# A change to a kernel

A Trainium2 kernel in raw Bass. Each change is traced through the code before it is run; then its result is given, and at the end why.

## The inputs

From the reference program:

~~~python
D_MODEL = 1024
BATCH = 1
SEQ = 1024
DEPTH = 1
GRID_W = 64
NA_HEAD_DIM = 64
NA_WIDTH = D_MODEL // 2
NA_HEADS = NA_WIDTH // NA_HEAD_DIM
NA_WIN_ROWS = 8
NA_WIN_COLS = 16
LRU_WIDTH = D_MODEL // 2
LRU_BLOCKS = 8
LRU_BLOCK_W = LRU_WIDTH // LRU_BLOCKS
LRU_C = 8.0
CONV_W = 4
FNET_WIDTH = D_MODEL // 2
FNET_GROUPS = 4
FNET_GROUP_W = FNET_WIDTH // FNET_GROUPS
N_BRANCH = 3
IN_COLS = 3 * NA_WIDTH + 2 * LRU_WIDTH + FNET_WIDTH
N_EXPERTS = 32
N_EXPERT_GROUPS = 8
EXPERTS_PER_GROUP = N_EXPERTS // N_EXPERT_GROUPS
TOP_K = 2
D_EXPERT = D_MODEL // 2
MOE_BLOCK = 128
EPS = 1e-6
kernel_name = "hybrid_na_rglru_fnet_moe_encoder"
_drawn_inputs = setup_inputs
def setup_inputs(seed: int = 0) -> dict:
    key = jax.random.key(seed)
    ks = jax.random.split(key, 32)
    L, D = DEPTH, D_MODEL
    f32 = jnp.float32
    def nrm(k, shape, fan_in, s=1.0):
        return jax.random.normal(k, shape, f32) * (s * fan_in ** -0.5)
    def small(k, shape, s=0.02):
        return jax.random.normal(k, shape, f32) * s
    u_lam = jax.random.uniform(ks[16], (L, 2, LRU_WIDTH), f32, minval=0.9, maxval=0.999)
    a_lam = u_lam ** (1.0 / LRU_C)
    lru_lambda = jnp.log(a_lam) - jnp.log1p(-a_lam)
    return {
        "x": jax.random.normal(ks[0], (BATCH, SEQ, D), f32),
        "c": jax.random.normal(ks[1], (BATCH, D), f32),
        "ada_w": nrm(ks[2], (L, D, 6 * D), D, 0.5),
        "ada_b": small(ks[3], (L, 6 * D)),
        "norm_mix_g": 1.0 + small(ks[4], (L, D), 0.05),
        "norm_ffn_g": 1.0 + small(ks[5], (L, D), 0.05),
        "w_in": nrm(ks[6], (L, D, IN_COLS), D),
        "w_branch_gate": nrm(ks[7], (L, D, N_BRANCH * D), D),
        "b_branch_gate": small(ks[8], (L, N_BRANCH * D)),
        "na_rpb": small(ks[9], (L, NA_HEADS, 2 * NA_WIN_ROWS - 1, 2 * NA_WIN_COLS - 1), 0.1),
        "lru_conv_w": nrm(ks[10], (L, CONV_W, LRU_WIDTH), CONV_W),
        "lru_conv_b": small(ks[11], (L, LRU_WIDTH)),
        "lru_w_r": nrm(ks[12], (L, 2, LRU_BLOCKS, LRU_BLOCK_W, LRU_BLOCK_W), LRU_BLOCK_W),
        "lru_b_r": small(ks[13], (L, 2, LRU_WIDTH)),
        "lru_w_i": nrm(ks[14], (L, 2, LRU_BLOCKS, LRU_BLOCK_W, LRU_BLOCK_W), LRU_BLOCK_W),
        "lru_b_i": small(ks[15], (L, 2, LRU_WIDTH)),
        "lru_lambda": lru_lambda,
        "w_proj_na": nrm(ks[17], (L, NA_WIDTH, D), NA_WIDTH),
        "w_proj_lru": nrm(ks[18], (L, LRU_WIDTH, D), LRU_WIDTH),
        "w_proj_fnet": nrm(ks[19], (L, FNET_WIDTH, D), FNET_WIDTH),
        "w_out": nrm(ks[20], (L, D, D), D),
        "w_router": nrm(ks[21], (D, N_EXPERTS), D),
        "router_bias": small(ks[22], (N_EXPERTS,), 0.01),
        "w_exp_gate": nrm(ks[23], (L, N_EXPERTS, D, D_EXPERT), D),
        "w_exp_up": nrm(ks[24], (L, N_EXPERTS, D, D_EXPERT), D),
        "w_exp_down": nrm(ks[25], (L, N_EXPERTS, D_EXPERT, D), D_EXPERT),
        "final_g": 1.0 + small(ks[26], (D,), 0.05),
    }
def setup_inputs(seed=0):
    import zlib
    import numpy as np
    out = dict(_drawn_inputs(seed))
    spreads = {}
    factors = {'b_branch_gate': 5.615, 'na_rpb': 7.632, 'lru_b_r': 29.321, 'lru_b_i': 8.0}
    for name, (base, spread) in spreads.items():
        noise = np.random.default_rng([zlib.crc32(name.encode()), seed]).standard_normal(out[name].shape)
        drawn = base * np.exp(spread * noise) if base else spread * noise
        out[name] = __import__('jax').numpy.asarray(drawn.astype(out[name].dtype))
    for name, factor in factors.items():
        out[name] = (out[name] * factor).astype(out[name].dtype)
    return out
~~~

## The kernel

This version passes the check below. Parts that the changes do not touch are left out, as marked.

~~~python
import concourse.bass as bass
from concourse import mybir
from contextlib import ExitStack
import numpy as np
D = 1024
T = 1024
P = 128
TT = T // P
KC = D // P
HALF = 512
GRID_W, ROWS = 64, 16
DH = 64
HEADS = 8
PAIRS = HEADS // 2
# ... lines 15 to 21 stand in the diff
NE, NG, EPG = 32, 8, 4
FE = 512
FC = FE // P
CAP = 32
SHIFT = 5
PAIR = 2 * CAP
# ... lines 28 to 30 left out
QT = D // 4
# ... lines 32 to 41 stand in the diff
    def mark(self, ins):
        ins.then_inc(self.sem, 1)
        self.n += 1
    def sync(self):
        self.eng.wait_ge(self.sem, self.n if self.dyn is None else self.dyn + self.n)
# ... lines 47 to 57 left out
    return EPG * group_at(i % NG) + i // NG
# ... lines 59 to 71 stand in the diff
    ctx = ExitStack()
    with ctx:
        ctx.enter_context(nc.allow_non_contiguous_dma("small parameter vectors are laid channel-major"))
        base = (nc.sbuf_base + 63) // 64 * 64
        def at(name, kb, shape, dt=f32):
            return nc.alloc_sbuf_tensor_at(name, shape, dt, offset=base + int(kb * 1024))
        def sem(name):
            return ctx.enter_context(nc.semaphore(name))
# ... lines 80 to 85 left out
        u_hi = at("u_hi", 0, [P, KC, T], f32r)
        u_lo = at("u_lo", 32, [P, KC, T], f32r)
# ... lines 88 to 107 stand in the diff
        xc = at("xc", 156, [P, T])
# ... lines 109 to 120 left out
        part = at("part", 195, [P, HALF])
# ... lines 122 to 162 left out
        before = at("before", 186, [P, P])
# ... lines 164 to 172 left out
        def small(name, shape, dt=f32):
            n = 1
            for s in shape[1:]:
                n *= s
            t = at(name, cur[0], shape, dt)
            cur[0] += (n * 4 + 31) // 32 * 32 / 1024
            assert base + cur[0] * 1024 <= nc.sbuf_usable_end, name
            return t
        ident = small("ident", [P, P])
        cvec = small("cvec", [P, KC])
        cact = small("cact", [P, KC])
        ms = small("ms", [P, TT])
        rstd = small("rstd", [P, TT])
        mod_b = small("mod_b", [P, 2, KC])
# ... lines 187 to 195 stand in the diff
        lam = small("lam", [P, 2, BC])
        lam_t = small("lam_t", [P, 4, 2, BC])
        decay = small("decay", [P, 2, BC])
# ... lines 199 to 206 left out
        quarter_f = small("quarter_f", [P, 1])
        pair_w = small("pair_w", [P, 2, TT])
        pair_s = small("pair_s", [P, 2, TT], i32)
# ... lines 210 to 216 stand in the diff
        d_y = nc.dram_tensor("d_y", (NPAIR * PAIR, D), f32, kind="Internal").ap()
# ... lines 218 to 224 left out
        mod_read, ld_mod, ada_done, acc_ps, mrow_ready, st_mod = (sem(n) for n in ("mod_read", "ld_mod", "ada_done", "acc_ps", "mrow_ready", "st_mod"))
        xt_ps, xt_full, u_hi_ready, u_lo_even, u_lo_odd = (sem(n) for n in ("xt_ps", "xt_full", "u_hi_ready", "u_lo_even", "u_lo_odd"))
# ... lines 227 to 236 stand in the diff
            "xc_ready", "lru_ps", "lru_read", "lru_free", "lru_sum", "lru_act", "lru_rad", "lru_root", "lru_done"))
        z_ps, z_copied, z_ready, f_ps, f_sin, f_done = (sem(n) for n in ("z_ps", "z_copied", "z_ready", "f_ps", "f_sin", "f_done"))
        ld_pr, pr_split, br_tmp_ready, br_ready = (sem(n) for n in ("ld_pr", "pr_split", "br_tmp_ready", "br_ready"))
        pr_ps, gated = sem("pr_ps"), sem("gated")
# ... lines 241 to 252 left out
        ld_xg, gu_ps, y_ps, st_y = ([sem(f"e_{n}{h}") for h in range(2)] for n in ("ld_xg", "gu_ps", "y_ps", "st_y"))
        xg_ps, xT_ready, silu_ready, act_ready, ht_ps, actT_ready, y_evac = (
            sem("e_" + n) for n in ("xg_ps", "xT", "silu", "act", "ht_ps", "actT", "y_evac"))
# ... lines 256 to 271 left out
                 "d": w_exp_down[0].rearrange("e (a p) n -> e p a n", p=P)}
# ... lines 273 to 294 stand in the diff
        def hold(eng):
# ... lines 296 to 298 left out
        def _(sp):
            def load_job(k, kind, ch):
                if k >= 2:
# ... lines 302 to 308 stand in the diff
            for b in range(4):
# ... lines 310 to 315 left out
            for t in range(TT):
# ... lines 317 to 330 stand in the diff
                    for side in range(2):
                        src = w[0, d].rearrange("(c s) i j -> s i c j", s=2)[side]
                        dst = bd[64 * side:64 * side + 64, (2 * g + d) * BC:(2 * g + d + 1) * BC, 64 * side:64 * side + 64]
                        sp.dma_start(dst, src).then_inc(ld_bd, 16)
            sp.dma_start(chan[:], k_chan).then_inc(ld_chan, 16)
            sp.dma_start(t_nyq[:], k_nyq).then_inc(ld_chan, 16)
# ... lines 337 to 357 stand in the diff
                    sp.dma_start(wo[0][:], wo_v[:, :, HF[0]]).then_inc(ld_wo[0], 16)
# ... lines 359 to 426 left out
        def _(pool):
# ... lines 428 to 438 left out
            def split(k, par, need, wait_half, raw=None):
                pool.wait_ge(ld_w[par], need)
                if wait_half is not None:
                    pool.wait_ge(job_half, wait_half)
                hold(pool)
                raw = w_raw[par] if raw is None else raw
                ch(pool.tensor_copy(w_hi[par][:], raw[:]))
                pool.tensor_tensor(w_lo[par][:], raw[:], w_hi[par][:].bitcast(f32), SUB).then_inc(w_split, 1)
            pool.memset(rpb_pad[:], 0.0).then_inc(rpb_set, 1)
# ... lines 448 to 452 left out
            for n in range(1, 2 * KC, 2):
# ... lines 454 to 479 stand in the diff
                pool.wait_ge(job_evac, 2 * (GATE0 - BC + 1 + cc))
                pool.tensor_tensor(yr, lx[:, 0, cc, :], yr, MUL).then_inc(lru_done, 1)
# ... lines 482 to 537 left out
            for t in range(TT):
                if t >= YBUF:
                    pool.wait_ge(fin_ready_x, t - YBUF + 1)
                for k, y in enumerate((y0, y1)):
                    pool.indirect_dma_start(out=y[t % YBUF][:], out_offset=None, in_=d_y,
# ... lines 543 to 549 stand in the diff
                    b = 2 * v + h
                    pe.wait_ge(ld_ada[b % 3], 16 * (b // 3 + 1))
                    for i in range(KC // 2):
                        kc = h * (KC // 2) + i
                        for j in range(P // QUAD):
                            last = pe.matmul(ps[QUAD * j:QUAD * (j + 1), 2 * v, 0:2 * P], crep[:, kc, :],
# ... lines 556 to 571 left out
            def job_half_mms(k, par, h, need_split, need_evac):
                def gen():
                    if h == 0:
                        pe.wait_ge(w_split, need_split)
                    if need_evac is not None:
                        pe.wait_ge(job_evac, need_evac)
                    n = 0
                    for kc in range(KC):
                        for a, b in ((w_hi, u_hi), (w_hi, u_lo), (w_lo, u_hi)):
                            n += 1
                            ins = pe.matmul(ps[:, 5 + h, :], a[par][:, kc, :], b[:, kc, HF[h]], start=(n == 1), stop=(n == MM))
                            if n == MM:
                                ins.then_inc(job_half, 1)
                            yield
                return gen()
            def run(gen, n=10 ** 9):
                for _ in range(n):
# ... lines 589 to 597 stand in the diff
                if n < 2 * KC:
# ... lines 599 to 644 left out
            for cc in range(BC):
# ... lines 646 to 650 left out
                channel_dft(cc, 1)
# ... lines 652 to 705 stand in the diff
                        if g == 0:
                            pe.wait_ge(job_evac, 2 * (PRO + PER * hp) + 2)
                        transpose_v(g)
                run(fg)
# ... lines 710 to 801 left out
            for i in range(NE):
# ... lines 803 to 806 left out
                with pe.Fori(ends[i - 1] if i else 1, ends[i]) as p:
# ... lines 808 to 821 left out
                    for h in range(2):
                        pe.wait_ge(actT_ready, p * 2 + h)
                        pe.wait_ge(y_evac, p * 2 + h)
                        down(h, i)
# ... lines 826 to 832 stand in the diff
            def squares(t):
                sc.wait_ge(ld_x[t], 16)
                ch(sc.activation(junk[:], xn[:, t, :], ACT.Square, accum_out=ms[:, t:t + 1]))
            def roots(th):
                half = slice(4 * th, 4 * th + 4)
                sc.activation(rstd[:, half], ms[:, half], ACT.Copy).then_inc(ms_ready, 1)
# ... lines 839 to 852 left out
            sc.activation(lam_t[:, 1], lam_t[:, 0], ACT.Exp, scale=-1.0).then_inc(lam_act, 1)
            sc.wait_ge(lam_in, 2)
            sc.activation(lam_t[:, 3], lam_t[:, 2], ACT.Ln).then_inc(lam_act, 1)
# ... lines 856 to 863 stand in the diff
            flat = lambda a: a.rearrange("p a b -> p (a b)")
            def lru_factors(cc, d):
# ... lines 866 to 877 left out
                sc.activation(t_a[:], t_a[:], ACT.Tanh, scale=dec, bias=dec).then_inc(lru_act, 1)
# ... lines 879 to 881 left out
            for k in range(2):
                for h in range(2):
# ... lines 884 to 890 stand in the diff
# ... lines 891 to 893 left out
                for i, bank in enumerate((4, 7)):
                    ins = sc.activation(flat(z[:, 0, 2 * i:2 * i + 2, :]), ps[:, bank, :], ACT.Copy)
                ins.then_inc(z_copied, 1)
# ... lines 897 to 901 left out
                sc.activation(sin_part[:], ps[:, 7, :], ACT.Copy).then_inc(f_sin, 1)
                lru_roots(cc, 1)
                first_evac(k + 1, 1)
# ... lines 905 to 939 stand in the diff
            sc.wait_ge(lru_done, 4)
            sc.wait_ge(f_done, 4)
            for h in range(2):
                sc.wait_ge(st_y[h], 16)
# ... lines 944 to 1007 left out
            for t in range(TT + 1):
# ... lines 1009 to 1012 left out
                if t:
                    m = t - 1
                    sc.wait_ge(fin_ready_x, m + 1)
                    sc.activation(junk2[:], x1[:, m, :], ACT.Square, accum_out=ms2[:, m:m + 1]).then_inc(fin_ms, 1)
                    sc.wait_ge(fin_root, 2 * m + 1)
                    sc.activation(ms2[:, m:m + 1], rstd2[:, m:m + 1], ACT.Sqrt).then_inc(fin_root, 1)
# ... lines 1019 to 1025 stand in the diff
            def normalise(th):
                half = slice(4 * th, 4 * th + 4)
                dve.wait_ge(ms_ready, 2 * th + 1)
                dve.tensor_scalar(rstd[:, half], rstd[:, half], 1.0 / D, EPS, MUL, ADD).then_inc(ms_ready, 1)
# ... lines 1030 to 1080 left out
            ch.mark(dve.tensor_scalar(lru_b[:], lru_b[:], 0.5, None, MUL))
            ch(dve.tensor_scalar(decay2[:], decay[:], -8.0, None, MUL))
# ... lines 1083 to 1097 stand in the diff
                ch(dve.tensor_scalar(o[:], xr, conv_w[:, 2, cc:cc + 1], conv_b[:, cc:cc + 1], MUL, ADD))
                ch(dve.scalar_tensor_tensor(o[:, 2:], xr[:, :T - 2], conv_w[:, 0, cc:cc + 1], o[:, 2:], MUL, ADD))
                ch(dve.scalar_tensor_tensor(o[:, 1:], xr[:, :T - 1], conv_w[:, 1, cc:cc + 1], o[:, 1:], MUL, ADD))
                dve.scalar_tensor_tensor(o[:, :T - 1], xr[:, 1:], conv_w[:, 3, cc:cc + 1], o[:, :T - 1], MUL, ADD).then_inc(xc_ready, 1)
# ... lines 1102 to 1137 left out
            for cc in range(BC):
# ... lines 1139 to 1142 left out
                if cc + 1 < BC:
# ... lines 1144 to 1201 stand in the diff
            for b in range(3):
                if b:
                    dve.wait_ge(pr_ps, 2 * KC * b + PR_PRIME)
# ... lines 1205 to 1335 left out
                ch(dve.tensor_reduce(top, t3("slot"), AX.X, ALU.max))
# ... lines 1337 to 1394 left out
_INS = ["x", "c", "ada_w", "ada_b", "norm_mix_g", "norm_ffn_g", "w_in", "w_branch_gate", "b_branch_gate",
        "na_rpb", "lru_conv_w", "lru_conv_b", "lru_w_r", "lru_b_r", "lru_w_i", "lru_b_i", "lru_lambda",
# ... lines 1397 to 1405 stand in the diff
    pos = 2 * np.pi * (np.outer(t, k) % T) / T
# ... lines 1407 to 1413 stand in the diff
        "k_sin": f(np.sin(pos) / np.sqrt(T)),
        "k_nyq": f(np.broadcast_to(((-1.0) ** j)[:, None] / np.sqrt(T), (P, TT // 2))),
# ... lines 1416 to 1432 left out
~~~

## The check

Each version is built for the chip and then run in the instruction-level simulator with its race detector on. The run must end, and the outputs must be finite and agree with the reference within bounds. A version can fail by a data race, a semaphore race, a deadlock, NaN or inf, wrong values, a read of memory that it has not written, or a refusal by the build. The simulator fills memory that was never written with NaN and refuses most reads of bytes that still belong to an earlier tile. The race detector takes semaphore waits and drains, with what follows from them, as order. Queue order serves between TensorE's matmuls and transposes, except in the row-tile case below; on another engine it does not order a compute instruction's write after an earlier compute instruction's read, whatever the distance. It also counts as data races, when nothing orders them, two engines on one PSUM bank and 32-partition quadrant, reads included; two matmuls from different row tiles of one tiling mode into one bank and quadrant; and two Pool instructions in which different Q7 cores both read or both write the same 16 partitions, the cores being counted from each operand's start partition. A wait on an engine's compute instruction covers its earlier compute instructions. Most reads of SBUF or PSUM bytes last written under another tensor's name are refused, padding included.

## Change 1, to the kernel above

~~~diff
--- before.py
+++ after.py
@@ -15,7 +15,18 @@
 WIN_R, WIN_C = 8, 16
 NREL = 2 * WIN_R - 1
 RELC = 2 * WIN_C - 1
-RPAD = 128
+QR, QC = 8, 16
+KR, KW = 12, 32
+KEYS = KR * KW
+KT = KEYS // P
+CBLK = GRID_W // QC
+UNITS = ROWS // QR * CBLK
+COL0 = (0, 8, 24, 32)
+KIND = (0, 1, 1, 2)
+KINDS = 3
+SETS = ROWS // QR * KINDS
+PADR = NREL + 2 * (QR - 1) - 6
+PADC = 64
 BW = 512
 BC = BW // P
 GROUPS = 4
@@ -32,10 +43,7 @@
 EPS = 1e-6
 NEG = -1e30
 YBUF = 4
-PRIME = 2
 QUAD = 32
-def done(n):
-    return n + 1 + PRIME
 class Chain:
     def __init__(self, eng, sem):
         self.eng, self.sem, self.n, self.dyn = eng, sem, 0, None
@@ -59,13 +67,19 @@
 def matrix_at(i, w):
     m = 3 * i + "gud".index(w)
     return m % RING, 16 * (m // RING + 1)
-def band(r):
-    return min(max(r - WIN_R // 2, 0), ROWS - WIN_R)
+def place(u):
+    hp, r = divmod(u, UNITS)
+    return (hp,) + divmod(r, CBLK)
+def bias_set(u):
+    hp, half, c = place(u)
+    return (hp * 2 + half) * KINDS + KIND[c]
+def last_unit(n):
+    return n // KINDS * CBLK + (0, 2, 3)[n % KINDS]
 def build(nc, x, c, ada_w, ada_b, norm_mix_g, norm_ffn_g, w_in, w_branch_gate, b_branch_gate,
           na_rpb, lru_conv_w, lru_conv_b, lru_w_r, lru_b_r, lru_w_i, lru_b_i, lru_lambda,
           w_proj_na, w_proj_lru, w_proj_fnet, w_out, w_router, router_bias,
           w_exp_gate, w_exp_up, w_exp_down, final_g,
-          k_ident, k_window, k_before, k_chan, k_cos, k_sin, k_nyq, out):
+          k_ident, k_colmask, k_rowmask, k_before, k_chan, k_cos, k_sin, k_nyq, out):
     f32, f32r, i32, bf16 = mybir.dt.float32, mybir.dt.float32r, mybir.dt.int32, mybir.dt.bfloat16
     ALU, ACT, AX = mybir.AluOpType, mybir.ActivationFunctionType, mybir.AxisListType
     ADD, SUB, MUL = ALU.add, ALU.subtract, ALU.mult
@@ -88,20 +102,19 @@
         u_full = [at(f"u_full{i}", kb, [P, HALF]) for i, kb in enumerate((64, 66, 76, 78))]
         y_na = at("y_na", 64, [P, BC, T])
         lx = at("lx", 80, [P, 3, BC, T])
-        qT = at("qT", 128, [P, 2, T])
+        qT = at("qT", 128, [P, 2, 2, CBLK, P])
         kT = at("kT", 136, [P, 2, T])
-        vT = at("vT", 144, [P, T])
-        vtok = at("vtok", 148, [P, 2, 15, P])
-        bias = at("bias", 163, [P, 2, NREL * GRID_W])
-        window = at("window", 170.5, [P, GRID_W])
+        vT = at("vT", 100, [P, CBLK, ROWS, KW])
+        prob = at("prob", 144, [P, 2, 2, KEYS])
+        probT = at("probT", 150, [P, 2, KT, P])
+        vtok = at("vtok", 153, [P, 2, 4 * CBLK, P])
+        bias = at("bias", 195, [P, 3, 2, KEYS])
         w_raw = [at(f"w_raw{i}", 171 + 4 * i, [P, KC, P]) for i in range(2)]
         w_hi = [at(f"w_hi{i}", 179 + 4 * i, [P, KC, P], f32r) for i in range(2)]
         w_lo = [at(f"w_lo{i}", 187 + 4 * i, [P, KC, P], f32r) for i in range(2)]
-        prob = [at(f"prob{i}", 195 + 2 * i, [P, HALF]) for i in range(2)]
-        probT = [at(f"probT{i}", 199 + 2 * i, [P, 4, P]) for i in range(2)]
-        q_bd = [at(f"q_bd{i}", 203 + 0.5 * i, [P, P]) for i in range(2)]
-        o_bd = [at(f"o_bd{i}", 204 + 0.5 * i, [P, P]) for i in range(2)]
-        rpb_pad = at("rpb_pad", 195, [HEADS * NREL, RPAD])
+        rpb_pad = at("rpb_pad", 204, [4 * PADR, 2, PADC])
+        table = at("table", 100, [4 * PADR, KINDS * QC, KW])
+        colmask = at("colmask", 106, [4 * PADR, KINDS * QC, KW])
         t_cos = at("t_cos", 128, [P, TT // 2, HALF])
         t_sin = at("t_sin", 136, [P, TT // 2, HALF])
         bd = at("bd", 148, [P, 16, P])
@@ -187,9 +200,10 @@
         norm_g = small("norm_g", [P, KC])
         modv = small("modv", [P, 2, KC])
         u_scale = small("u_scale", [P, KC])
-        nmax = small("nmax", [P, 2])
-        rsum = small("rsum", [P, 2])
-        rinv = small("rinv", [P, 2])
+        nmax = small("nmax", [P, 2, 2])
+        rsum = small("rsum", [P, 2, 2])
+        rinv = small("rinv", [P, 2, 2])
+        rowmask = small("rowmask", [P, 2, 2 * KR])
         conv_w = small("conv_w", [P, 4, BC])
         conv_b = small("conv_b", [P, BC])
         lru_b = small("lru_b", [P, 4, BC])
@@ -210,7 +224,7 @@
         starts = small("starts", [1, NE + 1], i32)
         zero_i = small("zero_i", [CAP, LIST], i32)
         ps = ctx.enter_context(nc.psum_tensor("ps", [P, 8, HALF], f32))
-        d_rpb = nc.dram_tensor("d_rpb", (HEADS * NREL, RPAD), f32, kind="Internal")
+        d_table = nc.dram_tensor("d_table", (HEADS, KINDS, QC, PADR, KW), f32, kind="Internal")
         d_mod = nc.dram_tensor("d_mod", (4, D), f32, kind="Internal").ap()
         d_u2 = nc.dram_tensor("d_u2", (T, D), f32, kind="Internal").ap()
         d_list = nc.dram_tensor("d_list", (CAP * LIST, 1), i32, kind="Internal").ap()
@@ -227,10 +241,11 @@
         ld_w = [sem(f"ld_w{i}") for i in range(2)]
         w_split, job_half, job_evac = sem("w_split"), sem("job_half"), sem("job_evac")
         vt_ps, vt_evac = sem("vt_ps"), sem("vt_evac")
-        q_staged, s_ps, s_biased, p_ready, pt_ps, pt_ready, o_ps, o_ready, ot_ps, y_ready = (sem("at_" + n) for n in (
-            "q_staged", "s_ps", "s_biased", "p_ready", "pt_ps", "pt_ready", "o_ps", "o_ready", "ot_ps", "y_ready"))
-        rpb_set, rpb_in, rpb_out, bias_ready = (sem(n) for n in ("rpb_set", "rpb_in", "rpb_out", "bias_ready"))
-        ld_bias = sem("ld_bias")
+        s_ps, s_biased, p_exp, p_ready, pt_ps, pt_ready, o_ps, y_ready = (sem("at_" + n) for n in (
+            "s_ps", "s_biased", "p_exp", "p_ready", "pt_ps", "pt_ready", "o_ps", "y_ready"))
+        rpb_set, rpb_in, ld_mask, table_set, st_table, bias_ready = (sem(n) for n in (
+            "rpb_set", "rpb_in", "ld_mask", "table_set", "st_table", "bias_ready"))
+        ld_bias = [sem(f"ld_bias{i}") for i in range(3)]
         bd_zero, ld_bd, ld_chan, ld_dft = sem("bd_zero"), sem("ld_bd"), sem("ld_chan"), sem("ld_dft")
         lam_act, lam_in, decay_ready = (sem(n) for n in ("lam_act", "lam_in", "decay_ready"))
         xc_ready, lru_ps, lru_read, lru_free, lru_sum, lru_act, lru_rad, lru_root, lru_done = (sem(n) for n in (
@@ -273,22 +288,25 @@
         u2_rows = d_u2.rearrange("t (q n) -> (t q) n", q=4)
         u2_d = d_u2.rearrange("(t p) d -> p t d", p=P)
         Q, K, V, XR, YR, FR = range(6)
-        FIRST_JOBS = [(XR, 0), (FR, 0), (XR, 1), (FR, 1), (XR, 2), (FR, 2), (XR, 3), (FR, 3), (V, 0), (YR, 0), (Q, 0), (K, 0)]
-        FILL = [[(kind, hp + 1) for kind in (V, Q, K)] for hp in range(PAIRS - 1)] + [[(YR, ch) for ch in range(1, BC)]]
+        FIRST_JOBS = [(XR, 0), (FR, 0), (XR, 1), (FR, 1), (XR, 2), (FR, 2), (XR, 3), (FR, 3), (V, 0), (YR, 0), (K, 0), (Q, 0)]
+        FILL = [[(kind, hp + 1) for kind in (V, K, Q)] for hp in range(PAIRS - 1)] + [[(YR, ch) for ch in range(1, BC)]]
         PRO, PER = len(FIRST_JOBS), len(FILL[0])
         GATE0 = PRO + PER * PAIRS
         BRANCH = [0, 2 * D, D]
-        VT0 = 6
+        VT0 = 3
         XBANK = [4, 7, 0, 1]
         MM = 24
         HF = [slice(0, HALF), slice(HALF, T)]
-        BACK = [slice(63, None, -1), slice(127, 63, -1)]
-        def finish_unit(n_jobs, i, h):
-            return (MM * (2 * i + h + 1) - 1) // (n_jobs * 2 * MM // ROWS)
+        SHARE = 2 * MM * PER // UNITS
+        SBANK, TBANK, YBANK = (0, 2), (3, 4), 7
+        def finish_at(i, h):
+            u, n = divmod(MM * (2 * i + h + 1) - 1, SHARE)
+            return u, n // (SHARE // 2)
         GATED_PRIME = 4
         GATED_ALL = 6 * KC + GATED_PRIME
         PR_PRIME = 4
-        ATT_ALL = done(PAIRS * ROWS - 1)
+        ATT_ALL = PAIRS * UNITS
+        cells = lambda a: a.rearrange("p (r c) -> p r c", c=GRID_W)
         def half_of(a, half):
             n = a.shape[1] // 2
             return a[:, half * n:(half + 1) * n, :]
@@ -302,7 +320,7 @@
                     sp.wait_ge(w_split, k - 1)
                 cols = slice(kind * BW + ch * P, kind * BW + (ch + 1) * P)
                 sp.dma_start(w_raw[k % 2][:], w_in_v[:, :, cols]).then_inc(ld_w[k % 2], 16)
-            for dst, src in ((cvec[:], c[0].rearrange("(p c) -> p c", c=KC)), (ident[:], k_ident), (window[:], k_window),
+            for dst, src in ((cvec[:], c[0].rearrange("(p c) -> p c", c=KC)), (ident[:], k_ident), (rowmask[:], k_rowmask),
                              (mod_b[:], ada_b[0, :2 * D].rearrange("(v p c) -> p v c", v=2, c=KC)),
                              (norm_g[:], chan_major(norm_mix_g[0]))):
                 sp.dma_start(dst, src).then_inc(ld_const, 16)
@@ -317,14 +335,22 @@
                 sp.dma_start(xn[:, t, :], x_v[:, t, :]).then_inc(ld_x[t], 16)
             load_job(2, *FIRST_JOBS[2])
             sp.wait_ge(rpb_set, 1)
-            sp.dma_start(rpb_pad[:, 48:48 + RELC], na_rpb[0].rearrange("h r c -> (h r) c")).then_inc(rpb_in, 16)
-            sp.wait_ge(rpb_in, 16)
-            sp.dma_start(d_rpb.ap(), rpb_pad[:]).then_inc(rpb_out, 16)
-            def load_bias(hp):
+            for head in range(HEADS):
+                p0 = head % 4 * PADR + 4
+                sp.dma_start(rpb_pad[p0:p0 + NREL, head // 4, QC:QC + RELC], na_rpb[0, head]).then_inc(rpb_in, 16)
+            def store_table(g):
+                sp.wait_ge(table_set, g + 1)
+                for i in range(4):
+                    dst = d_table.ap()[4 * g + i].rearrange("k i r c -> r (k i) c")
+                    sp.dma_start(dst, table[i * PADR:(i + 1) * PADR]).then_inc(st_table, 16)
+            def load_bias(n):
+                if n >= 3:
+                    sp.wait_ge(s_biased, 2 * (last_unit(n - 3) + 1))
+                hp, half, kind = n // SETS, n // KINDS % 2, n % KINDS
                 for side in range(2):
-                    src = bass.AP(d_rpb, ((2 * hp + side) * NREL) * RPAD, [[1, GRID_W], [RPAD, NREL], [1, GRID_W]])
-                    dst = bias[64 * side:64 * side + 64, hp % 2, :].rearrange("p (r c) -> p r c", r=NREL)
-                    sp.dma_start(dst, src).then_inc(ld_bias, 16)
+                    first = (((2 * hp + side) * KINDS + kind) * QC * PADR + 4 * (1 - half)) * KW
+                    src = bass.AP(d_table, first, [[KW, QR], [PADR * KW, QC], [1, KEYS]])
+                    sp.dma_start(bias[:, n % 3, side, :], src).then_inc(ld_bias[n % 3], 16)
             sp.wait_ge(bd_zero, 1)
             for g, w in enumerate((lru_w_r, lru_w_i)):
                 for d in range(2):
@@ -337,21 +363,37 @@
             sp.wait_ge(ada_used, 4)
             sp.dma_start(t_cos[:], k_cos.rearrange("(t p) n -> p t n", p=P)).then_inc(ld_dft, 16)
             sp.dma_start(t_sin[:], k_sin.rearrange("(t p) n -> p t n", p=P)).then_inc(ld_dft, 16)
-            sp.wait_ge(rpb_out, 16)
-            load_bias(0)
-            for k in range(3, PRO):
+            load_job(3, *FIRST_JOBS[3])
+            sp.wait_ge(xt_ps, 2 * KC)
+            sp.dma_start(colmask[:].rearrange("p a b -> p (a b)"), k_colmask.partition_broadcast(4 * PADR)).then_inc(ld_mask, 16)
+            for k in range(4, PRO):
                 load_job(k, *FIRST_JOBS[k])
+                if k < 6:
+                    store_table(k - 4)
+            jobs = [job for pair_jobs in FILL for job in pair_jobs]
+            load_job(PRO, *jobs[0])
+            load_job(PRO + 1, *jobs[1])
+            sp.wait_ge(f_done, 4)
+            for h in range(2):
+                sp.wait_ge(st_y[h], 16)
+            sp.wait_ge(st_table, 16 * HEADS)
+            for n in range(3):
+                load_bias(n)
+            load_job(PRO + 2, *jobs[2])
             for hp in range(PAIRS):
-                for i, job in enumerate(FILL[hp]):
-                    load_job(PRO + PER * hp + i, *job)
-                if hp == PAIRS - 1:
-                    break
-                sp.wait_ge(bias_ready, hp + 1)
-                if hp:
-                    sp.wait_ge(s_biased, done(ROWS * hp - 1))
-                else:
-                    sp.wait_ge(f_done, 4)
-                load_bias(hp + 1)
+                n, i = SETS * hp, PER * (hp + 1)
+                more = hp < PAIRS - 1
+                load_bias(n + 3)
+                if more:
+                    load_job(PRO + i, *jobs[i])
+                load_bias(n + 4)
+                load_bias(n + 5)
+                if more:
+                    load_job(PRO + i + 1, *jobs[i + 1])
+                    load_bias(n + 6)
+                    load_bias(n + 7)
+                    load_job(PRO + i + 2, *jobs[i + 2])
+                    load_bias(n + 8)
             for b in range(3):
                 if b == 2:
                     sp.wait_ge(pr_ps, 2 * KC + PR_PRIME)
@@ -454,26 +496,55 @@
                 kc, th = n % KC, n // KC
                 pool.wait_ge(u_hi_ready, n + 1)
                 pool.tensor_tensor(u_lo[:, kc, HF[th]], u_full[n % 4][:], u_hi[:, kc, HF[th]].bitcast(f32), SUB).then_inc(u_lo_odd, 1)
-            def mask_bias(sl, need):
-                pool.wait_ge(ld_bias, need)
-                b3 = bias[:, sl, :].rearrange("p (r c) -> p r c", c=GRID_W)
-                win = window[:].unsqueeze(1).to_broadcast([P, NREL, GRID_W])
-                pool.tensor_tensor(b3, b3, win, ADD).then_inc(bias_ready, 1)
+            def build_table(g):
+                if g:
+                    pool.wait_ge(st_table, 16 * 4)
+                for kind in range(KINDS):
+                    v = rpb_pad[:, g, QC - 8 * kind:QC - 8 * kind + KW]
+                    shifted = bass.AP(v.tensor, v.offset, [v.ap[0], [1, QC], [1, KW]])
+                    own = slice(kind * QC, (kind + 1) * QC)
+                    ins = pool.tensor_tensor(table[:, own, :], shifted, colmask[:, own, :], ADD)
+                    if kind == KINDS - 1:
+                        ins.then_inc(table_set, 1)
+                    else:
+                        ch.mark(ins)
+            def mask_bias(n):
+                pool.wait_ge(ld_bias[n % 3], 32 * (n // 3 + 1))
+                b3 = bias[:, n % 3].rearrange("p h (r c) -> p (h r) c", c=KW)
+                rows = rowmask[:, n // KINDS % 2, :].unsqueeze(2).to_broadcast([P, 2 * KR, KW])
+                pool.tensor_tensor(b3, b3, rows, ADD).then_inc(bias_ready, 1)
             pool.wait_ge(ld_const, 16 * 5)
             split(2, 0, 32, 2)
-            mask_bias(0, 32)
+            pool.wait_ge(rpb_in, 16 * HEADS)
+            pool.wait_ge(ld_mask, 16)
+            build_table(0)
             pool.wait_ge(zero_set, 1)
             spare = (NPAIR - NE) // 2 * PAIR
             for h in range(2):
                 rows = d_y[NE * PAIR + spare * h:NE * PAIR + spare * (h + 1), :].rearrange("(p k) (a n) -> p (k a) n", p=P, n=2 * P)
                 pool.dma_start(rows, zero_row[:].unsqueeze(1).to_broadcast([P, spare * D // P // (2 * P), 2 * P])).then_inc(st_y[h], 16)
-            for k in range(3, PRO):
+            def split_job(k):
                 split(k, k % 2, 16 * (k // 2 + 1), 2 * k - 2)
+            split_job(3)
+            build_table(1)
+            for k in range(4, PRO):
+                split_job(k)
+            for n in range(3):
+                mask_bias(n)
+            split_job(PRO)
+            split_job(PRO + 1)
             for hp in range(PAIRS):
-                for k in range(PRO + PER * hp, PRO + PER * (hp + 1)):
-                    split(k, k % 2, 16 * (k // 2 + 1), 2 * k - 2)
+                n, k = SETS * hp, PRO + PER * hp
+                mask_bias(n + 3)
+                mask_bias(n + 4)
+                split_job(k + 2)
+                mask_bias(n + 5)
                 if hp < PAIRS - 1:
-                    mask_bias((hp + 1) % 2, hp * 32 + 64)
+                    mask_bias(n + 6)
+                    split_job(k + 3)
+                    mask_bias(n + 7)
+                    mask_bias(n + 8)
+                    split_job(k + 4)
             pool.wait_ge(lru_sum, BC)
             for cc in range(BC - 1):
                 yr = lx[:, 1, cc, :]
@@ -543,7 +614,7 @@
                                             in_offset=bass.IndirectOffsetOnAxis(ap=pair_s[:, k, t:t + 1], axis=0)).then_inc(ld_y[t % YBUF], 16)
         @block.tensor
         def _(pe):
-            for s_, n_ in ((s_ps, PRIME), (pt_ps, PRIME), (o_ps, PRIME), (ot_ps, PRIME), (pr_ps, PR_PRIME), (acc_ps, 1), (gu_ps[1], 1), (y_ps[1], 1), (xg_ps, 1), (ht_ps, 1)):
+            for s_, n_ in ((pr_ps, PR_PRIME), (acc_ps, 1), (gu_ps[1], 1), (y_ps[1], 1), (xg_ps, 1), (ht_ps, 1)):
                 pe.sem_inc(s_, n_)
             def mod_vector(v):
                 for h in range(2):
@@ -589,9 +660,9 @@
                     if next(gen, "end") == "end":
                         return
             def transpose_v(g):
-                for i in range(4 * g, min(4 * g + 4, 15)):
-                    t0 = i * P if i < 8 else (i - 8) * P + GRID_W
-                    last = pe.transpose(ps[:, 1, (i % 4) * P:(i % 4 + 1) * P], vT[:, t0:t0 + P], ident[:])
+                for c in range(CBLK):
+                    src = vT[:, c, 4 * g:4 * g + 4, :].rearrange("p r k -> p (r k)")
+                    last = pe.transpose(ps[:, 1, c * P:(c + 1) * P], src, ident[:])
                 last.then_inc(vt_ps, 1)
             first_job = [job_half_mms(0, 0, h, 1, None) for h in range(2)]
             for n in range(2 * KC + 6):
@@ -652,54 +723,59 @@
                 half_job(2 * cc + 3, 0)
                 position_dft(cc)
                 half_job(2 * cc + 3, 1)
+            def scores(u):
+                hp, half, c = place(u)
+                if c == 0:
+                    pe.wait_ge(job_evac, 2 * (PRO + PER * hp) - 1 + half)
+                pe.wait_ge(s_biased, 2 * u)
+                for h in range(2):
+                    own = slice(DH * h, DH * (h + 1))
+                    keys = cells(kT[own, hp % 2])[:, 4 * half:4 * half + KR, COL0[c]:COL0[c] + KW]
+                    pe.matmul(ps[:, SBANK[h], 0:KEYS], qT[own, hp % 2, half, c, :], keys, start=True, stop=True).then_inc(s_ps, 1)
             pe.wait_ge(lru_read, 2 * BC)
-            for g in range(4):
+            for g in range(3):
                 half_job(2 * BC + 2 + g // 2, g % 2)
                 if g:
                     pe.wait_ge(vt_evac, g)
+                else:
+                    pe.wait_ge(f_done, 4)
                 transpose_v(g)
-            def scores(hp_k, r, u):
-                pe.wait_ge(q_staged, done(u))
-                pe.wait_ge(s_biased, done(u - 1))
-                rs = band(r) * GRID_W
-                rhs = kT[:, hp_k, rs:rs + HALF]
-                pe.matmul(ps[:, 0, :], q_bd[r % 2][:], rhs, start=True, stop=True).then_inc(s_ps, 1)
-            pe.wait_ge(job_evac, 2 * PRO)
-            scores(0, 0, 0)
-            pe.wait_ge(f_done, 4)
+            last_job = job_half_mms(PRO - 1, (PRO - 1) % 2, 1, PRO, 2 * (PRO - 1))
+            run(last_job, MM // 4)
+            pe.wait_ge(vt_evac, 3)
+            transpose_v(3)
+            scores(0)
+            run(last_job)
             def pair(hp):
-                par = hp % 2
-                nxt = (hp + 1) % 2
                 more = hp < PAIRS - 1
-                share = 2 * MM * PER // ROWS
                 def fill():
                     for k in range(PRO + PER * hp, PRO + PER * (hp + 1)):
                         for h in range(2):
                             yield from job_half_mms(k, k % 2, h, k + 1, 2 * k + h - 1)
                 fg = fill()
-                for r in range(ROWS):
-                    u = hp * ROWS + r
-                    if r < ROWS - 1:
-                        scores(par, r + 1, u + 1)
-                    elif more:
-                        scores(nxt, 0, u + 1)
-                    pe.wait_ge(p_ready, done(u))
-                    pe.wait_ge(pt_ready, done(u - 2))
-                    for i in range(4):
-                        last = pe.transpose(ps[:, 2 + 5 * (r % 2), i * P:(i + 1) * P], prob[r % 2][:, i * P:(i + 1) * P], ident[:])
-                    last.then_inc(pt_ps, 1)
-                    run(fg, share // 2)
-                    pe.wait_ge(pt_ready, done(u))
-                    pe.wait_ge(o_ready, done(u - 1))
-                    t0 = band(r) // 2 if band(r) % 2 == 0 else 8 + band(r) // 2
-                    for i in range(4):
-                        rhs = vtok[:, par, t0 + i, :]
-                        last = pe.matmul(ps[:, 3, 0:P], probT[r % 2][:, i, :], rhs, start=(i == 0), stop=(i == 3))
+                for r in range(UNITS):
+                    u = hp * UNITS + r
+                    _, half, c = place(u)
+                    if u + 1 < PAIRS * UNITS:
+                        scores(u + 1)
+                    pe.wait_ge(pt_ready, 2 * u)
+                    for h in range(2):
+                        pe.wait_ge(p_ready, 2 * u + h + 1)
+                        for i in range(KT):
+                            last = pe.transpose(ps[:, TBANK[h], i * P:(i + 1) * P], prob[:, u % 2, h, i * P:(i + 1) * P], ident[:])
+                        last.then_inc(pt_ps, 1)
+                    run(fg, SHARE // 2)
+                    pe.wait_ge(pt_ready, 2 * u + 2)
+                    if u >= 2:
+                        pe.wait_ge(y_ready, u - 1)
+                    cols = slice(u % 2 * P, (u % 2 + 1) * P)
+                    for i in range(KT):
+                        for h in range(2):
+                            own = slice(DH * h, DH * (h + 1))
+                            last = pe.matmul(ps[own, YBANK, cols], vtok[:, hp % 2, (half + i) * CBLK + c, own], probT[:, h, i, :],
+                                             start=(i == 0), stop=(i == KT - 1))
                     last.then_inc(o_ps, 1)
-                    run(fg, share - share // 2)
-                    pe.wait_ge(o_ready, done(u))
-                    pe.wait_ge(y_ready, done(u - 1))
-                    pe.transpose(ps[:, 4, 0:P], o_bd[r % 2][:], ident[:]).then_inc(ot_ps, 1)
+                    run(fg, SHARE - SHARE // 2)
                     if more and VT0 <= r < VT0 + 4:
                         g = r - VT0
                         pe.wait_ge(vt_evac, hp * 4 + 4 + g)
@@ -826,7 +902,7 @@
         @block.scalar
         def _(sc):
             ch = Chain(sc, ch_act)
-            for s_, n_ in ((p_ready, PRIME), (pt_ready, PRIME), (y_ready, PRIME), (silu_ready, 1), (y_evac, 3), (mrow_ready, 1), (st_mod, 16)):
+            for s_, n_ in ((silu_ready, 1), (y_evac, 3), (mrow_ready, 1), (st_mod, 16)):
                 sc.sem_inc(s_, n_)
             sc.wait_ge(ld_const, 16 * 5)
             sc.activation(cact[:], cvec[:], ACT.Silu).then_inc(cact_ready, 1)
@@ -856,8 +932,22 @@
             def evac(k, h, kind, ch, slot):
                 sc.wait_ge(job_half, 2 * k + (h + 1))
                 hold(sc)
-                dst = (qT[:, slot, HF[h]], kT[:, slot, HF[h]], vT[:, HF[h]])[kind] if kind < XR else lx[:, kind - XR, ch, HF[h]]
-                sc.activation(dst, ps[:, 5 + h, :], ACT.Gelu_apprx_tanh if kind == YR else ACT.Copy,
+                src = ps[:, 5 + h, :]
+                if kind == Q:
+                    dst = qT[:, slot, h].rearrange("p c (r i) -> p r c i", i=QC)
+                    src = src.rearrange("p (r c i) -> p r c i", c=CBLK, i=QC)[:, ::-1, :, ::-1]
+                elif kind == K:
+                    dst = kT[:, slot, HF[h]]
+                elif kind == V:
+                    if k < PRO:
+                        sc.wait_ge(st_table, 16 * HEADS)
+                    rows = slice(QR * h, QR * (h + 1))
+                    inner = bass.AP(src.tensor, src.offset + COL0[1], [src.ap[0], [COL0[2] - COL0[1], 2], [GRID_W, QR], [1, KW]])
+                    sc.activation(vT[:, 1:3, rows, :], inner, ACT.Copy)
+                    dst, src = vT[:, ::3, rows, :], src.rearrange("p (r c k) -> p c r k", c=2, k=KW)
+                else:
+                    dst = lx[:, kind - XR, ch, HF[h]]
+                sc.activation(dst, src, ACT.Gelu_apprx_tanh if kind == YR else ACT.Copy,
                               scale=DH ** -0.5 if kind == Q else 1.0).then_inc(job_evac, 1)
             def first_evac(k, h):
                 evac(k, h, *FIRST_JOBS[k], 0)
@@ -884,7 +974,6 @@
                     first_evac(k, h)
             sc.wait_ge(u_lo_even, KC)
             sc.wait_ge(u_lo_odd, KC)
-            sc.wait_ge(rpb_out, 16)
             sc.wait_ge(decay_ready, 1)
             for cc in range(BC):
                 k = 2 * cc + 2
@@ -905,35 +994,35 @@
             for k in range(2 * BC + 2, PRO):
                 for h in range(2):
                     first_evac(k, h)
-            def exps(r, u):
-                sc.wait_ge(s_biased, done(u))
-                sc.wait_ge(o_ready, done(u - 2))
-                sc.activation(prob[r % 2][:], prob[r % 2][:], ACT.Exp, bias=nmax[:, r % 2:r % 2 + 1],
-                              accum_out=rsum[:, r % 2:r % 2 + 1]).then_inc(p_ready, 1)
-            exps(0, 0)
+            def exps(u):
+                for h in range(2):
+                    sc.wait_ge(s_biased, 2 * u + h + 1)
+                    p = prob[:, u % 2, h, :]
+                    sc.activation(p, p, ACT.Exp, bias=nmax[:, u % 2, h:h + 1], accum_out=rsum[:, u % 2, h:h + 1]).then_inc(p_exp, 1)
+            exps(0)
             def pair(hp):
-                nxt = (hp + 1) % 2
-                for r in range(ROWS):
-                    u = hp * ROWS + r
-                    sc.wait_ge(pt_ps, done(u))
-                    sc.wait_ge(o_ps, done(u - 2))
-                    sc.activation(probT[r % 2][:].rearrange("p a b -> p (a b)"), ps[:, 2 + 5 * (r % 2), :], ACT.Copy).then_inc(pt_ready, 1)
-                    if r < ROWS - 1:
-                        exps(r + 1, u + 1)
-                    elif hp < PAIRS - 1:
-                        exps(0, u + 1)
-                    for i in range(PER):
-                        for h in range(2):
-                            if finish_unit(PER, i, h) == r:
-                                evac(PRO + PER * hp + i, h, *FILL[hp][i], nxt)
-                    sc.wait_ge(ot_ps, done(u))
+                for r in range(UNITS):
+                    u = hp * UNITS + r
+                    _, half, c = place(u)
+                    if u:
+                        sc.wait_ge(o_ps, u)
+                    for h in range(2):
+                        sc.wait_ge(pt_ps, 2 * u + h + 1)
+                        sc.activation(probT[:, h].rearrange("p a b -> p (a b)"), ps[:, TBANK[h], 0:KEYS], ACT.Copy).then_inc(pt_ready, 1)
+                    if u + 1 < PAIRS * UNITS:
+                        exps(u + 1)
+                    def finished(part):
+                        for i in range(PER):
+                            for h in range(2):
+                                if finish_at(i, h) == (r, part):
+                                    evac(PRO + PER * hp + i, h, *FILL[hp][i], (hp + 1) % 2)
+                    finished(0)
+                    sc.wait_ge(o_ps, u + 1)
                     hold(sc)
-                    for side in range(2):
-                        sl = slice(64 * side, 64 * side + 64)
-                        dst = y_na[sl, hp, r * GRID_W:(r + 1) * GRID_W]
-                        ins = sc.activation(dst, ps[sl, 4, BACK[side]], ACT.Copy)
-                        if side:
-                            ins.then_inc(y_ready, 1)
+                    src = ps[:, YBANK, u % 2 * P:(u % 2 + 1) * P].rearrange("p (r i) -> p r i", i=QC)[:, ::-1, ::-1]
+                    dst = cells(y_na[:, hp])[:, QR * half:QR * (half + 1), QC * c:QC * (c + 1)]
+                    sc.activation(dst, src, ACT.Copy).then_inc(y_ready, 1)
+                    finished(1)
             for hp in range(PAIRS):
                 pair(hp)
             sc.wait_ge(w_split, GATE0)
@@ -1019,7 +1108,7 @@
         @block.vector
         def _(dve):
             ch = Chain(dve, ch_dve)
-            for s_, n_ in ((s_biased, PRIME), (o_ready, PRIME), (gated, GATED_PRIME), (q_staged, PRIME), (ada_done, 1), (xT_ready, 1), (act_ready, 1), (actT_ready, 1)):
+            for s_, n_ in ((gated, GATED_PRIME), (ada_done, 1), (xT_ready, 1), (act_ready, 1), (actT_ready, 1)):
                 dve.sem_inc(s_, n_)
             dve.wait_ge(cact_ready, 1)
             dve.tensor_copy(crep[:], cact[:].unsqueeze(2).to_broadcast([P, KC, QUAD])).then_inc(crep_ready, 1)
@@ -1083,15 +1172,8 @@
             ch.mark(dve.memset(ones_f[:], 1.0))
             dve.tensor_scalar(decay[:], decay[:], -4.0, None, MUL).then_inc(decay_ready, 1)
             def v_tiles(g, par):
-                n = min(4, 15 - 4 * g)
-                dst = vtok[:, par, 4 * g:4 * g + n, :]
-                dve.tensor_copy(dst, ps[:, 1, 0:n * P].rearrange("p (a b) -> p a b", b=P)).then_inc(vt_evac, 1)
-            def stage_q(r, par):
-                for side in range(2):
-                    sl = slice(64 * side, 64 * side + 64)
-                    ins = dve.tensor_copy(q_bd[r % 2][sl, BACK[side]], qT[sl, par, r * GRID_W:(r + 1) * GRID_W])
-                    if side:
-                        ins.then_inc(q_staged, 1)
+                dst = vtok[:, par, CBLK * g:CBLK * (g + 1), :]
+                dve.tensor_copy(dst, ps[:, 1, :].rearrange("p (a b) -> p a b", b=P)).then_inc(vt_evac, 1)
             def conv(cc):
                 xr, o = lx[:, 0, cc, :], xc
                 dve.wait_ge(job_evac, 4 * cc + 2)
@@ -1144,58 +1226,35 @@
                     conv(cc + 1)
                 spectrum(cc)
                 lru_scan(cc, 1)
-            for h in range(2):
-                dve.wait_ge(st_y[h], 16)
-            ch.mark(dve.memset(q_bd[0][:], 0.0))
-            ch.mark(dve.memset(q_bd[1][:], 0.0))
-            ch.mark(dve.memset(o_bd[0][:], 0.0))
-            ch.mark(dve.memset(o_bd[1][:], 0.0))
+            dve.wait_ge(f_done, 4)
             for g in range(4):
                 dve.wait_ge(vt_ps, g + 1)
                 v_tiles(g, 0)
-            ch.sync()
-            dve.wait_ge(job_evac, 2 * (FIRST_JOBS.index((Q, 0)) + 1))
-            stage_q(0, 0)
-            stage_q(1, 0)
-            dve.wait_ge(bias_ready, 1)
-            def biased(r, u, par):
-                dve.wait_ge(s_ps, done(u))
-                dve.wait_ge(pt_ps, done(u - 2))
-                d0 = (band(r) - r + WIN_R - 1) * GRID_W
-                ch(dve.tensor_tensor(prob[r % 2][:], ps[:, 0, :], bias[:, par, d0:d0 + HALF], ADD))
-                dve.tensor_reduce(nmax[:, r % 2:r % 2 + 1], prob[r % 2][:], AX.X, ALU.max, negate=True).then_inc(s_biased, 1)
-            biased(0, 0, 0)
-            def pair(hp):
-                par = hp % 2
-                nxt = (hp + 1) % 2
-                for r in range(ROWS):
-                    u = hp * ROWS + r
-                    if r < ROWS - 1:
-                        biased(r + 1, u + 1, par)
-                    elif hp < PAIRS - 1:
-                        dve.wait_ge(bias_ready, hp + 2)
-                        biased(0, u + 1, nxt)
-                    if r < ROWS - 2:
-                        stage_q(r + 2, par)
-                    elif hp < PAIRS - 1:
-                        if r == ROWS - 2:
-                            dve.wait_ge(job_evac, 2 * (PRO + PER * hp) + 4)
-                        stage_q(r + 2 - ROWS, nxt)
-                    dve.wait_ge(o_ps, done(u))
-                    dve.wait_ge(p_ready, done(u))
-                    ch(dve.reciprocal(rinv[:, r % 2:r % 2 + 1], rsum[:, r % 2:r % 2 + 1]))
-                    dve.wait_ge(ot_ps, done(u - 2))
-                    for side in range(2):
-                        sl = slice(64 * side, 64 * side + 64)
-                        ins = dve.tensor_scalar(o_bd[r % 2][sl, sl], ps[sl, 3, sl], rinv[sl, r % 2:r % 2 + 1], None, MUL)
-                        if side:
-                            ins.then_inc(o_ready, 1)
+            def softmax(u):
+                dve.wait_ge(bias_ready, bias_set(u) + 1)
+                if u >= 2:
+                    dve.wait_ge(pt_ps, 2 * (u - 1))
+                sl = u % 2
+                for h in range(2):
+                    dve.wait_ge(s_ps, 2 * u + h + 1)
+                    ch.mark(dve.tensor_tensor(prob[:, sl, h, :], ps[:, SBANK[h], 0:KEYS], bias[:, bias_set(u) % 3, h, :], ADD))
+                ch.sync()
+                for h in range(2):
+                    dve.tensor_reduce(nmax[:, sl, h:h + 1], prob[:, sl, h, :], AX.X, ALU.max, negate=True).then_inc(s_biased, 1)
+                for h in range(2):
+                    dve.wait_ge(p_exp, 2 * u + h + 1)
+                    ch(dve.reciprocal(rinv[:, sl, h:h + 1], rsum[:, sl, h:h + 1]))
+                    dve.tensor_scalar(prob[:, sl, h, :], prob[:, sl, h, :], rinv[:, sl, h:h + 1], None, MUL).then_inc(p_ready, 1)
+            softmax(0)
+            for hp in range(PAIRS):
+                for r in range(UNITS):
+                    u = hp * UNITS + r
+                    if u + 1 < PAIRS * UNITS:
+                        softmax(u + 1)
                     if hp < PAIRS - 1 and VT0 <= r < VT0 + 4:
                         g = r - VT0
                         dve.wait_ge(vt_ps, hp * 4 + (g + 5))
-                        v_tiles(g, nxt)
-            for hp in range(PAIRS):
-                pair(hp)
+                        v_tiles(g, (hp + 1) % 2)
             yr = lx[:, 1, BC - 1, :]
             dve.wait_ge(job_evac, 2 * GATE0)
             dve.tensor_tensor(yr, lx[:, 0, BC - 1, :], yr, MUL).then_inc(lru_done, 1)
@@ -1397,9 +1456,12 @@
         "w_proj_na", "w_proj_lru", "w_proj_fnet", "w_out", "w_router", "router_bias",
         "w_exp_gate", "w_exp_up", "w_exp_down", "final_g"]
 def constants():
-    w, cc = np.arange(GRID_W)[:, None], np.arange(GRID_W)[None, :]
-    start = np.clip(w - WIN_C // 2, 0, GRID_W - WIN_C)
-    window = np.where((cc >= start) & (cc < start + WIN_C), 0.0, NEG)
+    i, key = QC - 1 - np.arange(QC)[:, None], np.arange(KW)[None, :]
+    first = [np.maximum(i - WIN_C // 2, 0), i, np.minimum(i + WIN_C // 2, KW - WIN_C)]
+    colmask = np.stack([np.where((key >= f0) & (key < f0 + WIN_C), 0.0, NEG) for f0 in first])
+    r, row = QR - 1 - np.arange(P)[:, None] // QC, np.arange(KR)[None, :]
+    first = [np.maximum(r - WIN_R // 2, 0), np.minimum(r, WIN_R // 2)]
+    rowmask = np.stack([np.tile(np.where((row >= f0) & (row < f0 + WIN_R), 0.0, NEG), (1, 2)) for f0 in first], 1)
     j = np.arange(P)
     chan = 2 * np.pi * (np.outer(j, j) % P) / P
     t, k = np.arange(T // 2), np.concatenate([np.arange(0, HALF, 2), np.arange(1, HALF, 2)])
@@ -1407,7 +1469,8 @@
     f = lambda a: np.ascontiguousarray(a, dtype=np.float32)
     return {
         "k_ident": f(np.eye(P)),
-        "k_window": f(np.concatenate([window[::-1], window[::-1]])),
+        "k_colmask": f(colmask.reshape(-1)),
+        "k_rowmask": f(rowmask),
         "k_before": f(np.triu(np.ones((P, P)), 1)),
         "k_chan": f(np.concatenate([np.cos(chan), np.sin(chan)], 1) / np.sqrt(P)),
         "k_cos": f(np.cos(pos) / np.sqrt(T)),
~~~

### Trace

1. Hunks in order.
- Constants: window rows replaced by 8x16 query blocks and 12x32 key blocks; KEYS=384, KT=3, CBLK=4, UNITS=8, SETS=6, PADR=23. `done` and `band` go; `place`, `bias_set`, `last_unit` come.
- SBUF: qT 128, kT 136, vT 100, prob 144, probT 150, vtok 153, bias 195, rpb_pad 204, table 100, colmask 106 (KiB); nmax, rsum, rinv grow; rowmask is new.
- DRAM `d_table`; semaphores p_exp, ld_mask, table_set, st_table, ld_bias[3].
- Job order K before Q; SHARE=18; banks S 0/2, T 3/4, Y 7.
- SP: rpb loads, table stores, bias loads, job loads.
- Pool: build_table, mask_bias, split order.
- PE: transpose_v, scores, pair. ScalarE: evac, exps, pair. DVE: v_tiles, softmax. Host masks.

2. Space. vT is 4\*16\*32\*4 = 8 KiB, 100..108. table and colmask are 6 KiB each, 100..106 and 106..112. prob is 6 KiB to 150, probT 3 KiB to 153, vtok 16 KiB to 169. bias is 3\*2\*384\*4 = 9216 bytes, exactly 195..204; rpb_pad is 512 bytes, 204..204.5. Of lx, slice 1 is 96..112, with channel 0 at 96..100, so table, colmask and vT lie on YR channels 1 to 3, which are first written in the last pair's fill. Lines 109 to 120 hide other tenants of 160..171 and 195..205.

3. Does the shifted table stay inside rpb_pad? Kind 0 starts at column 16 and reaches 16+15+31 = 62 < 64. Partition rows are 4..18 of each 23, memset covers the rest. The value is at index i+key-8\*kind; with i = 15-q this is key-q+15-8\*kind, and COL0-16c is 0,-8,-8,-16 for kinds 0,1,1,2. Right. `load_bias` starts at row 4(1-half) and reads up to 4+7+11 = 22, the last row. The relative row is 7-r+krow-4\*half, as needed.

4. Masks. Half 0 starts max(r-4,0), half 1 min(8+r-4,8)-4 = min(r,4). Columns: kind 1 start is 16+i-8-8 = i, kind 2 min(40+i,48)-32. `rowmask` is [128,2,24], `colmask` flattened 1536. These match the old band and window.

5. Table build order. `build_table(0)` waits rpb_in 128 and ld_mask 16. The colmask load waits xt_ps 16 after load_job(3), which needs w_split 2, already made. SP then does load_job(4) (w_split 3, split 2 comes before the build), store_table(0), load_job(5) (w_split 4). Pool splits job 3, then waits st_table 64, whose four stores are already issued. No cycle. st_table 64 is met only by all four completions, since the second group waits table_set 2.

6. The first V evacuation, job 8, writes vT over table and colmask: `sc.wait_ge(st_table, 16 * HEADS)` covers both, because the last stores follow table_set 2. Later V evacuations are separated by job_half from PE after its transposes.

7. V layout. `inner` takes columns 8..39 and 24..55 into c=1,2; `::3` takes 0..31 and 32..63 into c=0,3. transpose_v(g) makes tiles 4g+c; the product reads (half+i)\*4+c, absolute rows 4\*half+4i. Right. The Q evacuation reverses r and i in the source, giving partition (7-r)\*16+(15-i), as the tables expect; y is reversed back.

8. First attention phase. Job 10 h0 needs evac 19 by the fill formula 2k+h-1 (the helper is hidden); V evacs are 17 and 18. `last_job` waits 22, evac of (10,1). scores(0) waits 23, Q half 0; scores(4) waits 24. ScalarE needs only job_half for these.

9. Do v_tiles writes on DVE collide with earlier DVE reads of xc (156..160)? g=0 writes 153..155, in bd. For g=1, PE waits vt_evac 1, a DVE increment after lru_scan(3,1), then DVE waits vt_ps 2. That round trip orders the write after those reads. bd readers are PE instructions covered by vt_ps and s_ps.

10. Fill. 144 matmuls, 18 a unit, 9 a part. (0,0) ends at index 23: unit 1 part 0; (0,1) 47: (2,1); (1,0) 71: (3,1); (1,1) 95: (5,0); (2,0) 119: (6,1); (2,1) 143: (7,1). Needs: (13,0) starts at 48 in unit 2 and wants evac 25, made in unit 1; (14,1) starts at 120 in unit 6 and wants 28, made in unit 5. scores(8) wants 29, made at (6,1); scores(12) wants 30. V transposes at r=3 want 26, made at (2,1). All earlier.

11. Bias ring. load_bias(3) waits s_biased 2, load_bias(4) waits 6 (unit 2), load_bias(5) 8, load_bias(6) 10, load_bias(7) 14, load_bias(8) 16. Pool does mask 3, mask 4, split 14, mask 5, mask 6, split 15, mask 7, mask 8, split 16. SP load_job(15) waits w_split 14 (split 13, before mask 3); load_job(16) waits 15 (split 14, before mask 5); load_job(17) waits 16 (split 15, before mask 7). Set 4 is used at unit 5 and job 14 in unit 5; both are released by unit 2's softmax. The middle pair repeats this with load_bias(9) at 18. In the last pair the guards (`more` on SP, `hp < PAIRS - 1` on Pool) drop SP's job loads and Pool's splits, except the split of job 23, which SP loaded in the pair before.

12. Softmax. DVE reads bank 0/2, then `ch.sync()`, reduces, and scores(u+1) waits s_biased 2(u+1). Rewriting prob slot u%2 waits pt_ps 2(u-1), both heads of u-2. ScalarE's exp reads nmax and writes rsum; reciprocal waits p_exp. A later reciprocal overwrites rinv only after p_exp(u), which depends on s_biased(u), incremented after the tensor_scalar of u-2. Ordered.

13. Bank 7. PE writes unit u's columns while ScalarE may read u-1's? `pe.wait_ge(y_ready, u - 1)` alone covers only u-2. But PE also waits pt_ready 2u+2, and ScalarE's probT copies of u follow its y copy of u-1; a wait on them covers the earlier one. The next bank-7 write likewise waits. Closed. Heads 0 and 1 write quadrants 0-1 and 2-3, so the two `start` flags clear separate zero regions, as the Trainium skill's PSUM page gives them. The score matmuls sit in row tiles 0 and 64 but in banks 0 and 2.

14. probT rewrite waits o_ps u. vtok's other slot is last read in pair hp-1, before vt_ps. v_tiles at r waits vt_ps hp\*4+g+5 and PE waits vt_evac hp\*4+4+g; counts agree. ATT_ALL = 32 equals the y_ready total.

15. Early bias loads. They wait f_done 4 and st_y only. The hidden spectral and zero buffers would be released by these; whether an LRU temporary of the last scan lies in 195..204 stands in left-out lines. The removed `rpb_out` wait guarded rpb_pad at 195, which has moved to 204.

16. Legality. The bias DMA pairs a 2-D [128,384] destination with an [8,16,384] source, equal in elements and with partitions in dim 0 on the SBUF side. The score matmul has a [64,12,32] moving operand, 384 columns. PSUM reads have at most three free dims. Nothing printed forbids them.

17. No fault is found in the printed lines. The riskiest new access is PE's write of bank 7 beside ScalarE's read, closed by `pe.wait_ge(pt_ready, 2 * u + 2)`. The remainder of risk is the hidden tenants of 195..205 and the builder's view of differing DMA shapes. The forecast is a pass.

Verdict before the run: it passes the check (chance of passing: 77 in 100).

### Result

The version passed the check. It also gave the right result on a Trainium2 chip.

## Why change 1 passed

A near version failed with a semaphore race:

~~~text
SemaphoreRace: Pool (I-1214) waits for semaphore $155 ld_bias >= 32, which can be met by SP (I-307) (incremented it to 16), SP (I-308) (incremented it to 32) and also by SP (I-311) (incremented it to 80), SP (I-312) (incremented it to 96): on hardware the wait may pass after either.
~~~

From that version to this one:

~~~diff
--- before.py
+++ after.py
@@ -246,5 +246,5 @@
         rpb_set, rpb_in, ld_mask, table_set, st_table, bias_ready = (sem(n) for n in (
             "rpb_set", "rpb_in", "ld_mask", "table_set", "st_table", "bias_ready"))
-        ld_bias = sem("ld_bias")
+        ld_bias = [sem(f"ld_bias{i}") for i in range(3)]
         bd_zero, ld_bd, ld_chan, ld_dft = sem("bd_zero"), sem("ld_bd"), sem("ld_chan"), sem("ld_dft")
         lam_act, lam_in, decay_ready = (sem(n) for n in ("lam_act", "lam_in", "decay_ready"))
@@ -351,5 +351,5 @@
                     first = (((2 * hp + side) * KINDS + kind) * QC * PADR + 4 * (1 - half)) * KW
                     src = bass.AP(d_table, first, [[KW, QR], [PADR * KW, QC], [1, KEYS]])
-                    sp.dma_start(bias[:, n % 3, side, :], src).then_inc(ld_bias, 16)
+                    sp.dma_start(bias[:, n % 3, side, :], src).then_inc(ld_bias[n % 3], 16)
             sp.wait_ge(bd_zero, 1)
             for g, w in enumerate((lru_w_r, lru_w_i)):
@@ -510,5 +510,5 @@
                         ch.mark(ins)
             def mask_bias(n):
-                pool.wait_ge(ld_bias, 32 * (n + 1))
+                pool.wait_ge(ld_bias[n % 3], 32 * (n // 3 + 1))
                 b3 = bias[:, n % 3].rearrange("p h (r c) -> p (h r) c", c=KW)
                 rows = rowmask[:, n // KINDS % 2, :].unsqueeze(2).to_broadcast([P, 2 * KR, KW])
~~~

`load_bias(0)`, `load_bias(1)` and `load_bias(2)` are issued back to back by SP, six DMAs with nothing waiting between them. In the near version all six raise one `ld_bias`. The message shows the values 16 and 32 (I-307, I-308) against 80 and 96 (I-311, I-312). These are likely sets 0 and 2, with I-1214 as `mask_bias(0)`. Any 32 of the 96 could meet the wait, so set 0 might not have landed. That matches the Trainium skill's DMA page: DMAs in flight that share a semaphore can fill each other's count, so each in-flight slot needs its own.

Here `ld_bias[n % 3]` receives only the two DMAs of its own slot. `pool.wait_ge(ld_bias[n % 3], 32 * (n // 3 + 1))` needs all 32 of that load on top of the earlier loads of the slot. The next load of the slot waits `sp.wait_ge(s_biased, 2 * (last_unit(n - 3) + 1))`. That follows DVE's `bias_ready` wait for set n-3, hence Pool's wait on its load. For set 3 this means `s_biased` 2, then `ld_bias[0]` 64. No later increment can stand in for an earlier one.

The rule comes from the message and from the skill page.

The trace in hindsight. The forecast was right, but the place where the near version broke was never tested: step 11 counts `s_biased` and `w_split` around the ring and no `ld_bias` value. Step 11 supplies the `s_biased` wait before a slot's next load, but no step names the `bias_ready` wait that ties it to Pool's wait on the previous load.

Step 5, "already issued": nothing orders the stores before Pool's wait; SP merely can issue them without Pool's later work. Step 8, "needs only job_half for these": the V evacuations 17 and 18 also wait `st_table` 128 (`16 * HEADS`), as step 6 says. Step 11, "both are released by unit 2's softmax": the split of job 14 also waits `job_half` 26, which PE's fill raises later in unit 2, at index 47. Step 15, "f_done 4 and st_y only": SP also waits `st_table` 128 before the first bias load.

Steps 2, 8 and 15 leaned on left-out lines. The pass settles for the checker the hidden tenants and the DMA shapes.

To carry over. When a change loads a ring of buffers with several DMAs in flight, check that each slot has its own semaphore and that a slot's next load is ordered after the wait on its previous one, or after the increments which that wait counts.
